# A change to a kernel

A Trainium2 kernel in Tile. Each change is traced through the code before it is run; then its result is given, and at the end why.

## The inputs

From the reference program:

~~~python
D_MODEL = 2048
BATCH = 1
SEQ = 256
DEPTH = 2
GRID_W = 64
CTX_LEN = 256
N_EVEN = (DEPTH + 1) // 2
N_ODD = DEPTH // 2
POOL_WINDOWS = (2, 4, 8, 16)
N_POOL = 4
POOL_W = D_MODEL // 2
POOL_GROUP = POOL_W // N_POOL
RWKV_W = D_MODEL // 2
RWKV_HEAD = 64
RWKV_HEADS = RWKV_W // RWKV_HEAD
LORA_W = 64
GN_EPS = 64e-5
ATT_HEADS = 16
HEAD_DIM = D_MODEL // ATT_HEADS
KV_HEADS = 4
GROUP = ATT_HEADS // KV_HEADS
ATT_W = ATT_HEADS * HEAD_DIM
KV_W = KV_HEADS * HEAD_DIM
AXIS_DIM = HEAD_DIM // 2
ROPE_THETA = 10000.0
Q_BLOCK = 128
EV_GATE_W = POOL_W + RWKV_W
EV_IN = POOL_W + 3 * RWKV_W + 4 * LORA_W + EV_GATE_W
EV_SPLITS = (POOL_W, POOL_W + RWKV_W, POOL_W + 2 * RWKV_W, POOL_W + 3 * RWKV_W,
             POOL_W + 3 * RWKV_W + 2 * LORA_W, POOL_W + 3 * RWKV_W + 4 * LORA_W)
OD_IN = ATT_W + 2 * KV_W + ATT_W
DEEPNORM_ALPHA = (2 * DEPTH) ** 0.25
DEEPNORM_BETA = (8 * DEPTH) ** -0.25
DEPTH_2 = 1
N_MEM = 256
D_MIX = D_MODEL
GROUP_W = D_MIX // 4
GLA_HEADS = 4
def setup_inputs(seed=0):
    out = dict(first_inputs(seed))
    for name, value in second_inputs(seed + 1).items():
        if name != "x":
            out[name + "_2"] = value
    return out
def setup_inputs(seed=0):
    import zlib
    import numpy as np
    out = dict(_drawn_inputs(seed))
    spreads = {}
    factors = {'c_ctx': 2.729,
     'mod_b': 8.0,
     'pool_scale': 8.0,
     'rw_mu_lora': 4.712,
     'rw_w2': 8.0,
     'rw_a0': 8.0,
     'rw_k_k': 8.0,
     'rw_k_a': 7.379,
     'rw_gn_g': 8.0,
     'rw_gn_b': 8.0,
     'q_norm_g': 8.0,
     'k_norm_g': 8.0,
     'gla_gk_b_2': 5.535,
     'gla_norm_g_2': 8.0,
     'hy_ffn_b1_2': 8.0,
     'hy_ffn_b2_2': 7.44,
     'hy_sin_freq_2': 8.0,
     'grp_norm_g_2': 4.238,
     'mem_norm_g_2': 8.0,
     'final_norm_g_2': 2.741}
    for name, (base, spread) in spreads.items():
        noise = np.random.default_rng([zlib.crc32(name.encode()), seed]).standard_normal(out[name].shape)
        drawn = base * np.exp(spread * noise) if base else spread * noise
        out[name] = __import__('jax').numpy.asarray(drawn.astype(out[name].dtype))
    for name, factor in factors.items():
        out[name] = (out[name] * factor).astype(out[name].dtype)
    return out
~~~

## The kernel

This version passes the check below. Parts that the changes do not touch are left out, as marked.

~~~python
import math
import numpy as np
import concourse.bass as bass
import concourse.tile as tile
from concourse import mybir
from concourse.bass import ds, ts
F32 = mybir.dt.float32
F32R = mybir.dt.float32r
F16 = mybir.dt.float16
BF16 = mybir.dt.bfloat16
AF = mybir.ActivationFunctionType
ALU = mybir.AluOpType
# ... lines 13 to 15 left out
MUL, ADD, SUB, MAX, MIN = ALU.mult, ALU.add, ALU.subtract, ALU.max, ALU.min
P = 128
# ... lines 18 to 20 left out
CH = 64
NCH = 8
# ... lines 23 to 116 left out
class _U:
    def __init__(u, p, d, raw, OUT):
        u.p, u.d, u.raw, u.OUT = p, d, raw, OUT
class _K:
# ... lines 121 to 123 left out
        s.tc, s.nc, s.I, s.O, s.dbg = tc, tc.nc, I, O, dbg
    def T(s, tag, shape, dt=F32, bufs=1):
        return s.pool.tile(list(shape), dt, tag=tag, name=tag, bufs=bufs)
    def PS(s, tag, shape=(128, 512), dt=F32):
        return s.psum.tile(list(shape), dt, tag=tag, name=tag, bufs=s.psb[tag])
    def dump(s, name, ap, view=lambda o: o):
        if s.dbg and name in s.O:
            s.nc.sync.dma_start(view(s.O[name]), ap)
    def wload(s, src, k, c):
        nc = s.nc
        raw = s.T("raw", [P, k, c], bufs=s.nraw)
# ... lines 135 to 142 left out
        for k0 in range(0, n, 8):
# ... lines 144 to 148 left out
    def formB(s, W, c0, toks, accs, nk=KT, sub=2):
# ... lines 150 to 160 left out
        nc, I = s.nc, s.I
# ... lines 162 to 235 left out
    def par(s, name, i, src=None):
        g, r = s.pcol[name]
        if src is None:
            return s.PT[:, g, r + i:r + i + 1]
        return src[:, r + i:r + i + 1]
    def mod_prep(s):
        nc, I = s.nc, s.I
# ... lines 243 to 245 left out
        th = s.T("cth", [32, 128])
        nc.scalar.activation(th, cr, AF.Tanh, scale=0.5)
        nc.vector.scalar_tensor_tensor(th, th, 1.0, cr, ADD, MUL)
        nc.vector.tensor_scalar(th, th, 0.5, None, MUL)
        ps = s.PS("sc")
        nc.tensor.transpose(ps[:, 0:32], th, s.ident[0:32, 0:32])
        s.S4 = s.T("S4", [P, 16, 4], F32R)
        for w in range(2):
            nc.scalar.copy(s.S4[:, :, w], ps[:, 16 * w:16 * w + 16])
            nc.vector.tensor_sub(s.S4[:, :, 2 + w], ps[:, 16 * w:16 * w + 16], s.S4[:, :, w].bitcast(F32))
        s.MOD = [s.T("MOD%d" % l, [P, 2, 16, 2]) for l in range(2)]
        s.gsc = [s.dpool.tile([2, 2048], F32, tag="g%d" % l, name="g%d" % l) for l in range(2)]
    def mod(s, l, j0, j1):
        nc, I = s.nc, s.I
        for j in range(j0, j1):
            acc = s.PS("acc")
            for kc in range(8):
                hi, lo = s.wload(I["mod_w"][l, kc * 256:(kc + 1) * 256, j * 512:(j + 1) * 512].rearrange("(k p) c -> p k c", p=P), 2, 512)
                for kk in range(2):
                    k = kc * 2 + kk
                    nc.tensor.matmul(acc[0:4], s.S4[:, k], hi[:, kk], start=k == 0, stop=False)
                    nc.tensor.matmul(acc[0:4], s.S4[:, k], lo[:, kk], start=False, stop=k == 15)
            r5 = s.T("pv0", [5, 512])
            nc.scalar.dma_start(r5[4:5], I["mod_b"][l:l + 1, j * 512:(j + 1) * 512])
            nc.vector.tensor_copy(r5[0:4], acc[0:4])
            ps = s.PS("sc")
            if j < 8:
                for q in range(4):
                    nc.tensor.matmul(ps[:, 2 * q:2 * q + 2], r5[:, q * 128:(q + 1) * 128], s.sel, start=True, stop=True)
                dst = s.MOD[l][:, j // 4, 4 * (j % 4):4 * (j % 4) + 4, :]
                src = ps[:, 0:8].rearrange("p (a b) -> p a b", b=2)
# ... lines 277 to 290 stand in the diff
            row, c = [], 0
            while c < 2048:
                tag, n = tags[pos]
                pos += 1
                xt = s.T(tag, [P, n])
                nc.sync.dma_start(xt, src[0, (t % 2) * 128:(t % 2) * 128 + 128, c:c + n])
                row += [xt[:, i * 128:(i + 1) * 128] for i in range(n // 128)]
                c += n
            toks.append(row)
        s.AH = s.T("AH", [P, 16, 512], F32R)
        s.AL = s.T("AL", [P, 16, 512], F32R)
        for k in range(16):
            ps = s.PS("sc")
            for t in range(4):
                nc.tensor.transpose(ps[:, t * 128:(t + 1) * 128], toks[t][k], s.ident)
            tmp = s.T("tb", [P, 512])
            for w in range(2):
                sl = slice(256, 512) if w == 0 else slice(0, 256)
                sh, sc = s.MOD[0][:, 0, k, w:w + 1], s.MOD[0][:, 1, k, w:w + 1]
                nc.vector.tensor_scalar(tmp[:, sl], ps[:, sl], sc, sh, MUL, ADD)
            nc.scalar.copy(s.AH[:, k], tmp)
            nc.vector.tensor_sub(s.AL[:, k], tmp, s.AH[:, k].bitcast(F32))
    def evac_pad(s, tag, acc):
        nc = s.nc
        t = s.T(tag, [P, 2, 258])
        nc.vector.memset(t[:, :, 0:1], 0.0)
        nc.vector.memset(t[:, :, 257:258], 0.0)
        nc.scalar.copy(t[:, :, 1:257], acc.rearrange("p (a b) -> p a b", a=2))
        return t
    def shift(s, out, raw, d, mu, om, rows=slice(0, 128)):
        nc = s.nc
        nb = raw[rows, :, 0:256] if d == 0 else raw[rows, :, 2:258]
        t = s.T("tb", [P, 2, 256])
        nc.scalar.activation(t[rows], nb, AF.Copy, scale=mu)
        nc.vector.scalar_tensor_tensor(out[rows].rearrange("p (a b) -> p a b", a=2), raw[rows, :, 1:257], om, t[rows], MUL, ADD)
    def l0_lora(s):
        nc, W = s.nc, s.I["ev_w_in"][0]
        tw = s.T("TW", [P, 2, 512])
        s.TW, s.TA = tw[:, 0], tw[:, 1]
        for w, out in ((0, s.TW), (1, s.TA)):
            acc = s.PS("acc")
            s.formA(W, 4096 + 128 * w, 128, s.AH, s.AL, acc)
            raw = s.evac_pad("r0", acc)
            for d in range(2):
                rows = slice(64 * d, 64 * d + 64)
                s.shift(out, raw, d, s.par("mul", w)[rows], s.par("mul", w, s.PM)[rows], rows)
        nc.scalar.activation(s.TW, s.TW, AF.Tanh)
# ... lines 338 to 359 stand in the diff
        inv = s.T("inv", [P, 256])
        nc.scalar.dma_start(inv, I["kinv"][g:g + 1, :].broadcast_to([P, 256]))
# ... lines 362 to 368 stand in the diff
            s.formA(I["ev_w_in"][0], 128 * f, 128, s.AH, s.AL, acc)
            u = s.T("pu", [P, 2, 256 + 2 * LP])
# ... lines 371 to 377 stand in the diff
                nc.vector.tensor_add(cur[:, :, 0:L - n], src[:, :, 0:L - n], src[:, :, n:L])
                n, L = 2 * n, L - n
            o = cur[:, :, LP - w // 2:LP - w // 2 + 256]
            nc.vector.tensor_tensor(o, o, inv[:, None, :].broadcast_to([P, 2, 256]), MUL)
# ... lines 382 to 398 stand in the diff
        NC, C = NCH, CH
        hs = s.hs
        v3 = lambda t: t.rearrange("p (c t) -> p c t", c=NC)
        R, K, V = s.T("rs", [P, 512]), s.T("ks", [P, 512]), s.T("vs", [P, 512])
        for n, (o, rw) in enumerate(zip((R, K, V), raw)):
            i = d * 24 + n * 8 + p
            s.shift(o, rw, d, s.par("mu", i), s.par("mu", i, s.PM))
        w2 = s.T("w2", [P, 2, 128])
# ... lines 407 to 413 stand in the diff
        nc.vector.tensor_scalar(L, L, 1.0, None, ADD)
        A = s.T("aa", [P, 512])
# ... lines 416 to 422 stand in the diff
        Wi = s.T("wi", [P, 512])
        if d == 0:
            nc.vector.memset(W65[:, :, 0:1], 1.0)
            Wc, Wp, We = W65[:, :, 1:65], W65[:, :, 0:64], W65[:, :, 64:65]
        else:
            nc.vector.memset(W65[:, :, 64:65], 1.0)
            Wc, Wp, We = W65[:, :, 0:64], W65[:, :, 1:65], W65[:, :, 0:1]
        nc.scalar.activation(Wc, v3(S2), AF.Exp, scale=-c2)
        nc.scalar.activation(Wi, S2, AF.Exp, scale=c2)
        KK = s.T("kk", [P, 512])
        nc.scalar.activation(KK, K, AF.Copy, scale=s.par("kk", p))
        sq = s.T("tb", [P, 512])
        nc.scalar.activation(sq, KK, AF.Square)
        ps = s.PS("sc")
        nc.tensor.matmul(ps, s.blk, sq, start=True, stop=True)
        rn = s.T("rn", [P, 512])
        nc.scalar.activation(rn, ps, AF.Sqrt, bias=s.eps[:, 0:1])
        nc.vector.reciprocal(rn, rn)
        nc.vector.tensor_tensor(KK, KK, rn, MUL)
        m = s.T("tb", [P, 512])
        nc.vector.tensor_scalar(m, A, s.par("ka", p, s.PH), s.par("ka", p, s.PHM), MUL, ADD)
        KP = s.T("kp", [P, 512])
        nc.vector.tensor_tensor(KP, K, m, MUL)
        rk = s.T("tb", [P, 512])
        nc.vector.scalar_tensor_tensor(rk, R, s.par("rk", p), KP, MUL, MUL)
        ps = s.PS("sc")
        nc.tensor.matmul(ps, s.blk, rk, start=True, stop=True)
        if d == 0:
            nc.vector.tensor_tensor(OUT, ps, V, MUL)
        else:
            t = s.T("tb", [P, 512])
            nc.vector.tensor_tensor(t, ps, V, MUL)
            nc.vector.tensor_tensor(OUT, OUT, t, ADD)
        STK = s.T("S8", [P, 2, NC, 2, C])
        BK = s.T("BK", [P, NC, 2, C])
        BH = s.T("BH", [P, NC, 2, C])
        for h in range(2):
            nc.vector.tensor_tensor(STK[hs[h], h, :, 0, :], v3(KK)[hs[h]], Wp[hs[h]], MUL)
            nc.vector.tensor_tensor(STK[hs[h], h, :, 1, :], v3(R)[hs[h]], Wc[hs[h]], MUL)
        nc.vector.scalar_tensor_tensor(KK, A, 1.0, KK, ADD, MUL)
        nc.vector.scalar_tensor_tensor(BK[:, :, 0, :], v3(KK), -0.5, v3(Wi), MUL, MUL)
# ... lines 464 to 470 stand in the diff
        hs, osd = s.hs, s.osd
        fl = lambda t: t.rearrange("p c a t -> p c (a t)")
        UV = s.T("UV", [P, 2, NC, C])
        ZV = s.T("ZV", [P, 2, NC, C])
        BT = s.T("BT", [P, 2, NC, C])
        for g in range(2):
            cs = slice(4 * g, 4 * g + 4)
            ps = s.PS("sc", (P, 4, 128))
            for c in range(4):
                nc.tensor.transpose(ps[:, c], fl(BH)[:, 4 * g + c], s.ident)
            nc.scalar.copy(BT[:, :, cs, :].rearrange("p h c k -> p c h k"), ps.rearrange("p c (h k) -> p c h k", h=2))
        ps = s.PS("sc", (P, 4, 128))
        for c in range(4):
            nc.tensor.transpose(ps[:, c], V[:, c * 128:(c + 1) * 128], s.ident)
        pv = ps.rearrange("p c (h v) -> p c h v", h=2)
        for q in range(2):
# ... lines 487 to 493 stand in the diff
            for g in range(2):
                cs = slice(4 * g, 4 * g + 4)
                ps = s.PS("sc", (P, 4, 128))
                for c in range(4):
                    cc = 4 * g + c
                    nc.tensor.matmul(ps[:, c], fl(BK)[hs[h], cc], STK[hs[h], h, cc].rearrange("p a t -> p (a t)"), start=True, stop=True)
                bc = lambda a: a[:, None, :].broadcast_to([64, 4, a.shape[1]])
                nc.vector.tensor_tensor(AT[hs[h], cs, :], ps[0:64, :, 0:64], bc(mk[0:64, 0:64]), MUL)
                nc.vector.tensor_tensor(STK[osd[h], h, cs].rearrange("p c a t -> p c (a t)"), ps[64:128], bc(mk[64:128]), MUL)
                nc.vector.tensor_tensor(AB[:, h, cs, :], ps[0:64, :, 64:128], bc(mk[0:64, 64:128]), MUL)
        u.UV, u.ZV, u.BT, u.AT, u.AB = UV, ZV, BT, AT, AB
    def wkv_inv(s, u):
        nc, d, AT = s.nc, u.d, u.AT
        NC, C = NCH, CH
        hs = s.hs
        AT16 = s.T("at16", [P, NC, C], F16)
        nc.scalar.copy(AT16, AT)
        T16, Y16 = s.T("t16", [P, NC, C], F16), s.T("y16", [P, NC, C], F16)
        X16 = s.T("x16", [P, NC, C], F16)
        b8 = lambda a: a[:, None, :].broadcast_to([P, NC, C])
        def units(ps, l, r):
            for h in range(2):
                for c in range(NC):
                    nc.tensor.matmul(ps[hs[h], c], l(hs[h], c), r(hs[h], c), start=True, stop=True)
        ps = s.PS("iv", (P, NC, C))
        units(ps, lambda q, c: AT16[q, c], lambda q, c: s.id16[q])
        nc.vector.tensor_tensor(T16, ps, b8(s.lv[d][0]), MUL)
# ... lines 521 to 527 stand in the diff
            nc.vector.tensor_tensor(X16, px, b8(s.lv[d][l]), MUL)
            pt = s.PS("iv", (P, NC, C))
            units(pt, lambda q, c: Y16[q, c], lambda q, c: X16[q, c])
            py = s.PS("iv", (P, NC, C))
            units(py, lambda q, c: X16[q, c], lambda q, c: Y16[q, c])
            nc.vector.tensor_tensor(T16 if l < 5 else T32, pt, T16, ADD)
            nc.vector.tensor_tensor(Y16 if l < 5 else Y32, py, Y16, ADD)
        for it in range(2):
            dt = F16 if it == 0 else BF16
            Yc = s.T("y16", [P, NC, C], dt)
            nc.scalar.copy(Yc, Y32)
            E = s.T("x16", [P, NC, C], dt)
            D = s.T("tb", [P, NC, C])
            nc.vector.tensor_tensor(D, b8(s.id64), T32, SUB)
            pe = s.PS("iv", (P, NC, C))
            units(pe, lambda q, c: AT[q, c], lambda q, c: T32[q, c])
            nc.vector.tensor_tensor(E, pe, D, ADD)
            py = s.PS("iv", (P, NC, C))
            units(py, lambda q, c: E[q, c], lambda q, c: Yc[q, c])
            if it == 0:
                pt = s.PS("iv", (P, NC, C))
                units(pt, lambda q, c: Yc[q, c], lambda q, c: E[q, c])
                nc.vector.tensor_tensor(T32, pt, T32, ADD)
            nc.vector.tensor_tensor(Y32, py, Y32, ADD)
        u.Y32 = Y32
    def wkv_chain(s, u):
        nc, d = s.nc, u.d
        C = CH
        hs = s.hs
        UV, ZV, BT, AB, STK, We, Y32 = u.UV, u.ZV, u.BT, u.AB, u.STK, u.We, u.Y32
        order = list(range(8)) if d == 0 else [3, 2, 1, 0, 7, 6, 5, 4]
        for h in range(2):
            nc.vector.memset(ZV[hs[h], h, order[0], :], 0.0)
        YB = s.PS("yb")
        for n, c in enumerate(order):
            pr = s.PS("ch")
            for h in range(2):
                nc.tensor.matmul(pr[hs[h], 0:64], STK[:, h, c, 0, :], ZV[:, h, c, :], start=True, stop=True)
            R1 = s.T("R1", [P, 64], bufs=2)
            nc.scalar.copy(R1, pr[:, 0:64])
            for h in range(2):
                nc.tensor.matmul(pr[hs[h], 64:128], Y32[hs[h], c], R1[hs[h]], start=True, stop=True)
            nc.scalar.copy(UV[0:64, 0, c, :], pr[0:64, 64:128])
            nc.vector.tensor_copy(UV[0:64, 1, c, :], pr[64:128, 64:128])
            if n < 7:
                for h in range(2):
                    nc.tensor.matmul(pr[hs[h], 192:256], BT[:, h, c, :], UV[:, h, c, :], start=True, stop=True)
                for h in range(2):
                    nc.vector.scalar_tensor_tensor(ZV[hs[h], h, order[n + 1], :], ZV[hs[h], h, c, :], We[hs[h], c], pr[hs[h], 192:256], MUL, ADD)
            for h in range(2):
                o = YB[hs[h], c * C:(c + 1) * C]
                nc.tensor.matmul(o, UV[0:64, h, c, :], AB[:, h, c, :], start=True, stop=False)
                nc.tensor.matmul(o, ZV[:, h, c, :], STK[:, h, c, 1, :], start=False, stop=True)
# ... lines 581 to 587 stand in the diff
        nc.tensor.matmul(ps, s.blk, YS, start=True, stop=True)
        nc.vector.scalar_tensor_tensor(YS, ps, -1.0 / 64, YS, MUL, ADD)
        sq = s.T("tb", [P, 512])
        nc.scalar.activation(sq, YS, AF.Square)
        ps = s.PS("sc")
        nc.tensor.matmul(ps, s.blk, sq, start=True, stop=True)
        rn = s.T("rn", [P, 512])
        nc.scalar.activation(rn, ps, AF.Sqrt, bias=s.eps[:, 1:2], scale=1.0 / 64)
        nc.vector.reciprocal(rn, rn)
        nc.vector.tensor_tensor(YS, YS, rn, MUL)
        nc.vector.tensor_scalar(YS, YS, s.par("gng", d * 8 + p), s.par("gnb", d * 8 + p), MUL, ADD)
# ... lines 599 to 626 stand in the diff
    def layer_norm_rows(s, pieces):
        nc = s.nc
        st = s.T("bn", [P, 4, 6], bufs=2)
        for n in range(4):
            nc.vector.bn_stats(st[:, n], pieces[n])
        mv = s.T("mv", [P, 3], bufs=2)
# ... lines 633 to 636 left out
    def affine_rows(s, l, rows):
        nc, I = s.nc, s.I
        for n in range(4):
            g, b = s.T("rn", [P, 512]), s.T("cat", [P, 512])
# ... lines 641 to 645 left out
    def toT(s, rows, dst, scale, bias):
        nc = s.nc
        for k in range(0, 16, 2):
            ps = s.PS("sc", (P, 2, 256))
            for kk in range(2):
                for t in range(2):
                    nc.tensor.transpose(ps[:, kk, t * 128:(t + 1) * 128], rows[t][(k + kk) // 4][:, ((k + kk) % 4) * 128:((k + kk) % 4 + 1) * 128], s.ident)
            if bias is None:
                for kk in range(2):
                    nc.scalar.activation(dst[:, 0, k + kk], ps[:, kk], AF.Copy, scale=scale(k + kk))
                    nc.vector.scalar_tensor_tensor(dst[:, 1, k + kk], ps[:, kk], scale(k + kk), dst[:, 0, k + kk].bitcast(F32), MUL, SUB)
            else:
                tmp = s.T("tb", [P, 2, 256])
                for kk in range(2):
                    nc.vector.tensor_scalar(tmp[:, kk], ps[:, kk], scale(k + kk), bias(k + kk), MUL, ADD)
                nc.scalar.copy(dst[:, 0, k:k + 2], tmp)
# ... lines 662 to 664 left out
    def split(s, dst, f, src):
        s.nc.scalar.copy(dst[:, 0, f], src)
        s.nc.vector.tensor_sub(dst[:, 1, f], src, dst[:, 0, f].bitcast(F32))
    def l0_out(s):
        nc, I = s.nc, s.I
# ... lines 670 to 676 stand in the diff
        Z = [[], [], [], []]
        for t, tags in enumerate(((("UV", 2), ("ZV", 2)), (("BT", 2), ("rs", 1), ("ks", 1)), (("S8", 4),), (("BK", 2), ("BH", 2)))):
            for tag, n in tags:
                z = s.T(tag, [P, n * 512])
                c = len(Z[t]) * 512
                src = I["ctx"] if t < 2 else I["x"]
                nc.sync.dma_start(z, src[0, (t % 2) * 128:(t % 2) * 128 + 128, c:c + n * 512])
                Z[t] += [z[:, i * 512:(i + 1) * 512] for i in range(n)]
# ... lines 685 to 691 stand in the diff
                tmp = s.T("tb", [P, 512])
                nc.vector.tensor_tensor(tmp, accs[t], gb[1 if t < 2 else 0], MUL)
                nc.vector.scalar_tensor_tensor(Z[t][n], Z[t][n], ALPHA, tmp, MUL, ADD)
        gb1 = s.T("gb1", [P, 2, 2, 16])
        g0, r0 = s.pcol["lng"]
        b0, q0 = s.pcol["lnb"]
        for w in range(2):
            sc, sh = s.MOD[1][:, 1, :, w], s.MOD[1][:, 0, :, w]
            nc.vector.tensor_tensor(gb1[:, w, 0], s.PT[:, g0, r0:r0 + 16], sc, MUL)
            nc.vector.tensor_tensor(gb1[:, w, 1], s.PT[:, b0, q0:q0 + 16], sc, MUL)
            nc.vector.tensor_tensor(gb1[:, w, 1], gb1[:, w, 1], sh, ADD)
# ... lines 703 to 710 left out
        for t in range(2):
            for n in range(4):
                s.dump("x1", s.X[t][n], lambda o: o[t * 128:(t + 1) * 128, n * 512:(n + 1) * 512])
    def rope_tables(s, g, tc, tsn):
        nc, I = s.nc, s.I
        C, S = s.T(tc, [P, 2, 128]), s.T(tsn, [P, 2, 128])
        nc.scalar.dma_start(C, I["krope"][0].rearrange("(t p) d -> p t d", p=P))
        nc.scalar.dma_start(S, I["krope"][1].rearrange("(t p) d -> p t d", p=P))
        gb, gsw = s.T("kp", [P, 128]), s.T("rn", [P, 2, 2, 32])
# ... lines 720 to 748 left out
    def l1(s):
        nc, I = s.nc, s.I
        W = I["od_w_in"][0]
# ... lines 752 to 758 left out
        s.formB(W, 2048, tk, accs)
        KTs = [s.T("UV", [P, 2, 512]), s.T("ZV", [P, 2, 512])]
        for t in range(4):
            r = s.head_rstd(accs[t])
            kn = s.T("kp", [P, 512])
            nc.vector.tensor_tensor(h4(kn), h4(accs[t]), r[:, :, None].broadcast_to([P, 4, 128]), MUL)
            kr = s.T("kk", [P, 512])
# ... lines 766 to 770 left out
            for h in range(4):
                nc.tensor.transpose(ps[:, h], kr[:, h * 128:(h + 1) * 128], s.ident)
            for h in range(2):
# ... lines 774 to 780 stand in the diff
        CAT = s.T("AL", [P, 2, 16, 256], F32R)
        for j in range(4):
            accs = [s.PS("acc"), s.PS("acc")]
            s.formB(W, 512 * j, tk, accs)
            qT = s.T("BT", [P, 4, 256])
            rq = []
            for t in range(2):
                r = s.head_rstd(accs[t])
                nc.vector.tensor_scalar(r, r, 128.0 ** -0.5, None, MUL)
                rq.append(r)
                qr = s.T("kk", [P, 512])
# ... lines 792 to 795 left out
                nc.scalar.copy(qT[:, :, t * 128:(t + 1) * 128], ps)
            for h in range(4):
                f = 4 * j + h
                acc = s.PS("acc")
                s.formA(W, 3072 + 128 * f, 128, s.HL[:, 0], s.HL[:, 1], acc[:, 0:256])
                sg = s.T("sg", [P, 256])
                th = s.T("cat", [P, 256])
                nc.scalar.activation(th, acc[:, 0:256], AF.Tanh, scale=0.5)
                nc.vector.scalar_tensor_tensor(sg, th, 1.0, acc[:, 0:256], ADD, MUL)
# ... lines 805 to 836 left out
    def proj_ln(s, W, CAT):
        nc = s.nc
        for n in range(4):
            accs = [s.PS("acc"), s.PS("acc")]
            s.formB(W, n * 512, s.toks(CAT), accs)
            gb = s.T("pv0", [P, 512])
# ... lines 843 to 850 left out
    def proj_add(s, W, CAT, nk=KT):
# ... lines 852 to 858 left out
    def rms_rows(s, rows):
        nc = s.nc
        out = []
        for t, pc in enumerate(rows):
            ss = s.T("sm4", [P, 4], bufs=4)
# ... lines 864 to 871 left out
    def rms_T(s, rows, par, i0, dst):
        nc = s.nc
        rs = s.rms_rows(rows)
# ... lines 875 to 885 left out
    def mem_kv(s):
        nc, I = s.nc, s.I
# ... lines 888 to 895 left out
        rs = s.rms_rows(rows)
# ... lines 897 to 903 left out
    def mem_k(s, f):
        nc = s.nc
        acc = s.PS("acc")
        s.formA(s.I["w_xkv_2"][0], 128 * f, 128, s.MT[:, 0], s.MT[:, 1], acc[:, 0:256])
        o = s.T("op", [P, 256], bufs=2)
        nc.scalar.copy(o, acc[:, 0:256])
        nc.scalar.dma_start(s.kTd[f], o)
# ... lines 911 to 931 left out
    def hy_filters(s):
        nc, I = s.nc, s.I
# ... lines 934 to 944 left out
        for l, (w, x, b) in enumerate(((w1[0:33], ft, 0), (w2, None, 1))):
            ps = s.PS("ch")
            nc.tensor.matmul(ps[0:64, 0:256], w, x if l == 0 else hh[0], start=True, stop=True)
            h = s.T("pu" if l == 0 else "pv0", [64, 256])
            nc.vector.tensor_scalar(h, ps[0:64, 0:256], pr[:, b:b + 1], pr[:, 2:3], ADD, MUL)
            s.sin(h, 64)
            hh.append(h)
        s.Fd = s.dpool.tile([2, 5, P, 512], F32, tag="Fd", name="Fd")
# ... lines 953 to 955 left out
        for o in range(2):
            hs = []
            for d, tag in ((0, "BT"), (1, "TW")):
                c0 = (2 * o + d) * 512
                w3 = s.T("sg", [64, 512])
                nc.scalar.dma_start(w3, I["hy_ffn_w3_2"][0, :, c0:c0 + 512])
                dc = s.T("cat", [P, 512])
# ... lines 963 to 965 left out
                for t in range(2):
                    wn = s.T("tb", [P, 512])
                    nc.scalar.activation(wn, dc, AF.Exp, scale=tm[:, t:t + 1])
# ... lines 969 to 971 left out
                hs.append(h)
            tiles = []
            for m in range(4):
                ps = s.PS("iv")
# ... lines 976 to 982 stand in the diff
            nc.scalar.copy(ap, tiles[0])
            nc.vector.tensor_copy(ap[0:1], tiles[2][0:1])
            nc.vector.memset(tiles[2][0:1], 0.0)
            for m, t in enumerate(tiles + [ap]):
                nc.scalar.dma_start(s.Fd[o, m], t)
    def conv3(s, out, pad, name, f, nf):
        nc = s.nc
        nc.scalar.activation(out, pad[:, 0:256], AF.Copy, scale=s.par(name, f))
        nc.vector.scalar_tensor_tensor(out, pad[:, 1:257], s.par(name, nf + f), out, MUL, ADD)
        nc.vector.scalar_tensor_tensor(out, pad[:, 2:258], s.par(name, 2 * nf + f), out, MUL, ADD)
    def colsA(s, c0, m=128):
        acc = s.PS("acc")
        s.formA(s.I["w_in_2"][0], c0, m, s.H[:, 0], s.H[:, 1], acc[0:m, 0:256])
        return acc[0:m, 0:256]
    def group_rms(s, Y, gname, gi, f0):
        nc = s.nc
        ps = s.PS("ch")
        for i in range(4):
            sq = s.T("cat", [P, 256])
# ... lines 1002 to 1006 left out
        for i in range(4):
            g = s.par(gname, gi + i)
            nc.scalar.activation(s.MIX[:, 0, f0 + i], Y[:, i], AF.Copy, scale=g)
            nc.vector.scalar_tensor_tensor(s.MIX[:, 1, f0 + i], Y[:, i], g, s.MIX[:, 0, f0 + i].bitcast(F32), MUL, SUB)
            s.dump("mix", s.MIX[:, 0, f0 + i].bitcast(F32), lambda o: o[f0 + i])
    def hyena(s):
        nc, I = s.nc, s.I
        outs = []
        for b, tag in enumerate(("UV", "ZV", "BT")):
            o = s.T(tag, [P, 4, 256])
            for i in range(4):
                acc = s.colsA(2080 + 512 * b + 128 * i)
                u = s.T("pu", [P, 258])
                nc.vector.memset(u[:, 0:1], 0.0)
                nc.vector.memset(u[:, 257:258], 0.0)
                nc.scalar.copy(u[:, 1:257], acc)
                s.conv3(o[:, i], u, "hcv", 4 * b + i, 12)
            outs.append(o)
# ... lines 1025 to 1028 left out
        for q, tag in enumerate(("kk", "kp")):
            di = s.T(tag, [P, 2, 256])
            nc.sync.dma_start(di, I["kidft"][q * 256:(q + 1) * 256].rearrange("(m p) t -> p m t", p=P))
# ... lines 1032 to 1038 stand in the diff
            zt = [s.T(tag, [P, 512]) for tag in ("wi", "aa")]
            for t in range(2):
                ps = s.PS("sc", (P, 4, 128))
                for i in range(4):
                    nc.tensor.transpose(ps[:, i], Z[:, i, t * 128:(t + 1) * 128], s.ident)
                nc.scalar.copy(zt[t], ps.rearrange("p i c -> p (i c)"))
            Yf = []
            for m in range(2):
# ... lines 1047 to 1052 left out
                yr, yi = s.T("r0" if m == 0 else "k0", [P, 512]), s.T("v0" if m == 0 else "w65", [P, 512])
                tmp = s.T("tb", [P, 512])
# ... lines 1055 to 1058 left out
                tmp = s.T("tb", [P, 512])
                nc.vector.tensor_tensor(tmp, zi, A2, MUL)
                nc.vector.tensor_tensor(yi, yi, tmp, ADD)
                Yf.append((yr, yi))
# ... lines 1063 to 1071 left out
        nc, I = s.nc, s.I
# ... lines 1073 to 1109 left out
    def gla(s):
        nc, I = s.nc, s.I
        hs = [slice(0, 64), slice(64, 128)]
        acc = s.colsA(1536, 32)
        lr = s.T("pu", [32, 256])
        nc.scalar.copy(lr, acc)
        gw = s.T("pw", [32, 2, 256])
# ... lines 1117 to 1119 left out
        Q, K = s.T("r0", [P, 2, 256]), s.T("k0", [P, 2, 256])
        for t in range(2):
# ... lines 1122 to 1124 left out
            nc.scalar.copy(K[:, t], acc)
        accs = [s.PS("acc"), s.PS("acc")]
        s.formB(I["w_in_2"][0], 512, s.toks(s.H), accs)
        V = [s.T(tag, [P, 512]) for tag in ("rs", "ks")]
        for t in range(2):
            nc.scalar.copy(V[t], accs[t])
        SG = s.T("BT", [P, 4, 256])
        for h in range(4):
            acc = s.colsA(1024 + 128 * h)
            th = s.T("cat", [P, 256])
            nc.scalar.activation(th, acc, AF.Tanh, scale=0.5)
            nc.vector.scalar_tensor_tensor(SG[:, h], th, 1.0, acc, ADD, MUL)
# ... lines 1137 to 1143 stand in the diff
                ps = s.PS("ch")
                nc.tensor.matmul(ps[:, 0:256], gw[:, d, t * 128:(t + 1) * 128], lr, start=True, stop=True)
                z = s.T("wi", [P, 256])
                nc.vector.tensor_scalar(z, ps[:, 0:256], s.par("gkb", 2 * d + t), None, ADD)
                e = s.T("aa", [P, 256])
                nc.scalar.activation(e, z, AF.Abs)
                nc.scalar.activation(e, e, AF.Exp, scale=-1.0)
# ... lines 1151 to 1153 left out
                b = s.T("kk", [P, 256])
# ... lines 1155 to 1160 left out
                qe = s.T(qe_tags[d, t], [P, 2, 256])
                nc.scalar.activation(qe[:, 0], b, AF.Exp)
                nc.vector.tensor_tensor(qe[:, 0], qe[:, 0], Q[:, t], MUL)
                x = s.T("tb", [P, 256])
                nc.vector.tensor_tensor(r4(x), b4, bc(ref), SUB)
                qh, kh = s.T("kp", [P, 2, 256]), None
                nc.scalar.activation(qh[:, 0], x, AF.Exp)
                nc.scalar.activation(qh[:, 1], x, AF.Exp, scale=-1.0)
                nc.vector.tensor_tensor(qh[:, 0], qh[:, 0], Q[:, t], MUL)
                nc.vector.tensor_tensor(qh[:, 1], qh[:, 1], K[:, t], MUL)
                x = s.T("tb", [P, 256])
# ... lines 1172 to 1178 left out
                nc.scalar.copy(kT, ps[:, :, 0:128])
                dk = s.T("sm4", [P, 4], bufs=4)
                nc.scalar.activation(dk, last.rearrange("p c o -> p (c o)"), AF.Exp)
                mk = s.m2[d][:, 64:128] if d == 0 else s.m2[d][:, 0:64]
                for h in range(2):
# ... lines 1184 to 1186 left out
                        nc.tensor.matmul(ps[hs[c % 2], c // 2, 0:64], qh[hs[h], 1, cs], qh[hs[h], 0, cs], start=True, stop=True)
                    for q in range(2):
                        dst = PTm[hs[q], 2 * t + h, :, q * 64:(q + 1) * 64]
# ... lines 1190 to 1196 stand in the diff
                    pu = s.PS("yb")
                    for h in range(2):
                        rows = hs[c % 2]
                        nc.tensor.matmul(pu[hs[h], 0:128], kT[rows, c // 2, h * 64:(h + 1) * 64], V[c // 2][rows, (2 * t + h) * 128:(2 * t + h + 1) * 128], start=True, stop=True)
                    if n == 0:
                        nc.vector.tensor_copy(SS[:, 0], pu[:, 0:128])
                    else:
                        nc.vector.scalar_tensor_tensor(SS[:, n], SS[:, n - 1], dk[:, c:c + 1], pu[:, 0:128], MUL, ADD)
                QE[d, t], ST[d, t] = qe, SS
        O = s.T("UV", [P, 4, 256])
        for hd in range(4):
            t, h = hd // 2, hd % 2
            po = s.PS("ch")
            for m in range(2):
                nc.tensor.matmul(po[:, m * 128:(m + 1) * 128], V[m][:, hd * 128:(hd + 1) * 128], PTm[:, hd, m, :], start=True, stop=False)
                lst = []
                for c in (2 * m, 2 * m + 1):
                    if c > 0:
                        lst.append((0, c, c - 1))
                    if c < 3:
                        lst.append((1, c, 2 - c))
                for n, (d, c, i) in enumerate(lst):
                    cs = slice(c * 64, (c + 1) * 64)
                    nc.tensor.matmul(po[:, cs], ST[d, t][hs[h], i, :], QE[d, t][hs[h], 0, cs], start=False, stop=n == len(lst) - 1)
            nc.scalar.copy(O[:, hd], po[:, 0:256])
        for hd in range(4):
            sq = s.T("cat", [P, 256])
# ... lines 1224 to 1233 left out
    def cross(s):
        nc, I = s.nc, s.I
        CAT = s.T("AL", [P, 2, 16, 256], F32R)
        for h in range(4):
            q = s.T("UV", [P, 4, 256])
            for i in range(4):
                acc = s.PS("acc")
                s.formA(I["w_xq_2"][0], (4 * h + i) * 128, 128, s.H[:, 0], s.H[:, 1], acc[:, 0:256])
                nc.scalar.copy(q[:, i], acc[:, 0:256])
# ... lines 1243 to 1246 left out
            PTt = s.T("w65", [P, 2, 256])
            for t in range(2):
# ... lines 1249 to 1255 left out
                nc.scalar.copy(PTt[:, :, t * 128:(t + 1) * 128], pt[:, :, 0:128])
            for i in range(4):
# ... lines 1258 to 1261 left out
                nc.scalar.copy(CAT[:, 0, f], po[:, 0:256])
                nc.vector.tensor_sub(CAT[:, 1, f], po[:, 0:256], CAT[:, 0, f].bitcast(F32))
        s.proj_add(I["w_xo_2"][0], CAT)
    def swiglu(s):
# ... lines 1266 to 1272 stand in the diff
                break
            tl = s.T(tag, [P, n, 2, 256], F32R, bufs=2 if tag == "op" else 1)
            hid += [tl[:, i] for i in range(n)]
        for f in range(44):
            ag, au = s.PS("acc"), s.PS("iv")
            s.formA(W, 128 * f, 128, s.H[:, 0], s.H[:, 1], ag[:, 0:256])
            s.formA(W, 5632 + 128 * f, 128, s.H[:, 0], s.H[:, 1], au[:, 0:256])
            th = s.T("cat", [P, 256])
            nc.scalar.activation(th, ag[:, 0:256], AF.Tanh, scale=0.5)
            nc.vector.scalar_tensor_tensor(th, th, 1.0, ag[:, 0:256], ADD, MUL)
            hh = s.T("tb", [P, 256])
            nc.vector.scalar_tensor_tensor(hh, th, 0.5, au[:, 0:256], MUL, MUL)
            nc.scalar.copy(hid[f][:, 0], hh)
# ... lines 1286 to 1288 left out
    def block2(s):
        nc, I = s.nc, s.I
# ... lines 1291 to 1307 left out
        rs = s.rms_rows(s.X)
        for n in range(4):
            g = s.T("cat", [P, 512])
            nc.sync.dma_start(g, I["final_norm_g_2"][n * 512:(n + 1) * 512].rearrange("(o f) -> o f", o=1).broadcast_to([P, 512]))
            for t in range(2):
                nc.vector.scalar_tensor_tensor(s.X[t][n], s.X[t][n], rs[t], g, MUL, MUL)
                nc.sync.dma_start(s.O["out"][0, t * 128:(t + 1) * 128, n * 512:(n + 1) * 512], s.X[t][n])
    def xdump(s, name):
        for t in range(2):
            for n in range(4):
                s.dump(name, s.X[t][n], lambda o: o[t * 128:(t + 1) * 128, n * 512:(n + 1) * 512])
# ... lines 1319 to 1341 stand in the diff
        s.block2()
_INS = list(_SHAPES)
def kernel(**inputs):
# ... lines 1345 to 1349 left out
    I = {n: nc.dram_tensor(n, a.shape, F32, kind="ExternalInput").ap() for n, a in arrays.items()}
# ... lines 1351 to 1355 left out
~~~

## The check

Each version is built for the chip and then run in the instruction-level simulator with its race detector on. The run must end, and the outputs must be finite and agree with the reference within bounds. A version can fail by a data race, a semaphore race, a deadlock, NaN or inf, wrong values, a read of memory that it has not written, or a refusal by the build. The simulator fills memory that was never written with NaN and refuses most reads of bytes that still belong to an earlier tile. Tile gives a tile its slot at its first write; tiles of one tag take their slots in the order in which the code first writes them, while other ready work may be reordered; a deadlock over slots is found when the kernel is built. The race detector takes semaphore waits and drains, with what follows from them, as order. Queue order serves between TensorE's matmuls and transposes, except in the row-tile case below; on another engine it does not order a compute instruction's write after an earlier compute instruction's read, whatever the distance. It also counts as data races, when nothing orders them, two engines on one PSUM bank and 32-partition quadrant, reads included; two matmuls from different row tiles of one tiling mode into one bank and quadrant; and two Pool instructions in which different Q7 cores both read or both write the same 16 partitions, the cores being counted from each operand's start partition. A wait on an engine's compute instruction covers its earlier compute instructions. Most reads of SBUF or PSUM bytes last written under another tensor's name are refused, padding included.

## Change 1, to the kernel above

~~~diff
--- before.py
+++ after.py
@@ -277,14 +277,14 @@
                 nc.vector.tensor_scalar(dst, src, 1.0 if j >= 4 else 0.0, None, ADD)
             else:
                 nc.tensor.matmul(ps[0:2], s.sel, r5, start=True, stop=True)
-                gr = s.T("pv1", [2, 512])
+                gr = s.T("pu", [2, 512])
                 nc.vector.tensor_copy(gr, ps[0:2])
                 nc.scalar.dma_start(s.gsc[l][:, (j - 8) * 512:(j - 7) * 512], gr)
     def l0_h(s):
         nc, I = s.nc, s.I
         toks = []
         tags = [("S8", 2048), ("BK", 1024), ("BH", 1024), ("UV", 1024), ("ZV", 1024)]
-        tags += [(t, 512) for t in ("r0", "k0", "v0", "rs", "ks", "vs", "sl", "ss")]
+        tags += [(t, 512) for t in ("r0", "k0", "v0", "rs", "ks", "vs", "AT", "ss")]
         pos = 0
         for t in range(4):
             src = I["ctx"] if t < 2 else I["x"]
@@ -338,22 +338,40 @@
         s.dump("TW", s.TW)
         s.dump("TA", s.TA)
     def l0_rkv(s, p):
-        W = s.I["ev_w_in"][0]
-        out = []
-        for w, tag in enumerate(("r0", "k0", "v0")):
+        nc, W = s.nc, s.I["ev_w_in"][0]
+        for w in range(3):
             acc = s.PS("acc")
             s.formA(W, 1024 * (w + 1) + 128 * p, 128, s.AH, s.AL, acc)
-            out.append(s.evac_pad(tag, acc))
+            o = s.T("ev", [P, 512], bufs=2)
+            nc.scalar.copy(o, acc)
+            nc.scalar.dma_start(s.rkvT[p][w], o)
+    def l0_raw(s, p):
+        nc, out = s.nc, []
+        for w, tag in enumerate(("r0", "k0", "v0")):
+            t = s.T(tag, [P, 2, 258])
+            nc.vector.memset(t[:, :, 0:1], 0.0)
+            nc.vector.memset(t[:, :, 257:258], 0.0)
+            nc.sync.dma_start(t[:, :, 1:257], s.rkvT[p][w].rearrange("p (a b) -> p a b", a=2))
+            out.append(t)
         return out
     def silu_gate(s, f):
         nc = s.nc
         acc = s.PS("acc")
         s.formA(s.I["ev_w_in"][0], 4352 + 128 * f, 128, s.AH, s.AL, acc)
-        sg = s.T("sg", [P, 512], bufs=1)
-        th = s.T("tb", [P, 512])
+        sg = s.T("ev", [P, 512], bufs=2)
+        th = s.T("tg", [P, 512])
         nc.scalar.activation(th, acc, AF.Tanh, scale=0.5)
         nc.vector.scalar_tensor_tensor(sg, th, 1.0, acc, ADD, MUL)
-        return sg
+        nc.scalar.dma_start(s.sgT[f], sg)
+    def cat_out(s, f, src, scale):
+        nc = s.nc
+        sg = s.T("sg", [P, 512])
+        nc.sync.dma_start(sg, s.sgT[f])
+        if scale is not None:
+            nc.vector.tensor_scalar(src, src, scale, None, MUL)
+        nc.vector.scalar_tensor_tensor(sg, src, 0.5, sg, MUL, MUL)
+        nc.scalar.dma_start(s.catT[f], sg)
+        s.dump("cat", sg, lambda o: o[f])
     def l0_pool(s, g):
         nc, I = s.nc, s.I
         w = 2 << g
@@ -362,7 +380,7 @@
         pw = s.T("pw", [P, 2, 256])
         nc.scalar.dma_start(pw, I["pool_w"][0, g].rearrange("(k p) c -> p k c", p=P))
         pooled = []
-        LP = 16
+        LP = 8
         for h in range(2):
             f = 2 * g + h
             acc = s.PS("acc")
@@ -371,7 +389,7 @@
             nc.vector.memset(u[:, :, 0:LP], 0.0)
             nc.vector.memset(u[:, :, LP + 256:], 0.0)
             nc.scalar.copy(u[:, :, LP:LP + 256], acc.rearrange("p (a b) -> p a b", a=2))
-            cur = s.T("pv%d" % h, [P, 2, 256 + 2 * LP])
+            cur = s.T(("pv0", "cat")[h], [P, 2, 256 + 2 * LP])
             n, L = 1, 256 + 2 * LP
             while n < w:
                 src = u if n == 1 else cur
@@ -382,17 +400,12 @@
             nc.vector.tensor_sub(o, o, u[:, :, LP:LP + 256])
             pooled.append(o)
         for h in range(2):
-            f = 2 * g + h
             ps = s.PS("sc")
             for k in range(2):
                 nc.tensor.matmul(ps.rearrange("p (a b) -> p a b", a=2), pw[:, k, h * 128:(h + 1) * 128], pooled[k], start=k == 0, stop=k == 1)
-            sg = s.silu_gate(f)
-            t = s.T("tb", [P, 512])
-            nc.vector.tensor_scalar(t, ps, s.par("ps", f), 0.5, MUL, MUL)
-            cat = s.T("cat", [P, 512])
-            nc.vector.tensor_tensor(cat, t, sg, MUL)
-            nc.scalar.dma_start(s.catT[f], cat)
-            s.dump("cat", cat, lambda o: o[f])
+            t = s.T("tg", [P, 512])
+            nc.scalar.copy(t, ps)
+            s.cat_out(2 * g + h, t, s.par("ps", 2 * g + h))
     def wkv_prep(s, u):
         nc, I, p, d, raw, OUT = s.nc, s.I, u.p, u.d, u.raw, u.OUT
         c2 = 0.5 * CDEC
@@ -407,7 +420,7 @@
         r = slice(64 * d, 64 * d + 64)
         nc.scalar.dma_start(w2[r, 0], I["rw_w2"][0, d, :, p * 128:(p + 1) * 128])
         nc.scalar.dma_start(w2[r, 1], I["rw_a2"][0, d, :, p * 128:(p + 1) * 128])
-        L = s.T("sl", [P, 512])
+        L = s.T("ss", [P, 512])
         ps = s.PS("sc")
         nc.tensor.matmul(ps, w2[r, 0], s.TW[r], start=True, stop=True)
         nc.scalar.activation(L, ps, AF.Tanh, bias=s.par("w0", d * 8 + p, s.PH), scale=0.5)
@@ -416,7 +429,7 @@
         ps = s.PS("sc")
         nc.tensor.matmul(ps, w2[r, 1], s.TA[r], start=True, stop=True)
         nc.scalar.activation(A, ps, AF.Tanh, bias=s.par("a0", d * 8 + p, s.PH), scale=0.5)
-        S2 = s.T("ss", [P, 512])
+        S2 = L
         rv = (lambda t: t) if d == 0 else (lambda t: t[:, ::-1])
         nc.vector.tensor_tensor_scan(rv(S2), s.rm, rv(L), 0.0, MUL, ADD)
         W65 = s.T("w65", [P, NC, 65])
@@ -464,7 +477,9 @@
         nc.vector.tensor_tensor(BK[:, :, 1, :], v3(KP), v3(Wi), MUL)
         fl = lambda t: t.rearrange("p c a t -> p c (a t)")
         nc.vector.tensor_tensor(fl(BH), fl(BK), We.broadcast_to([P, NC, 2 * C]), MUL)
-        u.STK, u.BK, u.BH, u.We, u.V = STK, BK, BH, We, V
+        u.We = s.T("We", [P, NC, 1], bufs=2)
+        nc.vector.tensor_copy(u.We, We)
+        u.STK, u.BK, u.BH, u.V = STK, BK, BH, V
     def wkv_score(s, u):
         nc, d, STK, BK, BH, V = s.nc, u.d, u.STK, u.BK, u.BH, u.V
         NC, C = NCH, CH
@@ -487,7 +502,7 @@
             nc.scalar.copy(UV[64:128, :, q::2, :].rearrange("p h c v -> p c h v"), pv[hs[q]])
             for h in range(2):
                 nc.scalar.copy(ZV[osd[h], h, q::2, :], pv[hs[q], :, h])
-        AT = s.T("kk", [P, NC, C])
+        AT = s.T("AT", [P, NC, C])
         AB = s.T("BH", [64, 2, NC, C])
         mk = s.m2[d]
         for h in range(2):
@@ -521,7 +536,7 @@
         nc.vector.tensor_tensor(T16, T16, b8(s.id16), ADD)
         nc.vector.tensor_tensor(Y16, AT16, b8(s.lvT[d]), MUL)
         nc.vector.tensor_tensor(Y16, Y16, b8(s.id16), ADD)
-        T32, Y32 = s.T("wi", [P, NC, C]), s.T("aa", [P, NC, C])
+        T32, Y32 = s.T("T32", [P, NC, C]), s.T("Y32", [P, NC, C])
         for l in range(1, 6):
             px = s.PS("iv", (P, NC, C))
             units(px, lambda q, c: AT16[q, c], lambda q, c: T16[q, c])
@@ -581,7 +596,7 @@
         u.YB = YB
     def wkv_read(s, u):
         nc, p, d, OUT, YB = s.nc, u.p, u.d, u.OUT, u.YB
-        YS = s.T("ss", [P, 512])
+        YS = s.T("YS", [P, 512])
         nc.scalar.copy(YS, YB)
         s.dump("wkvy%d" % d, YS, lambda o: o[p])
         ps = s.PS("sc")
@@ -599,28 +614,42 @@
         nc.vector.tensor_tensor(OUT, OUT, YS, ADD)
     def l0(s):
         nc = s.nc
-        s.catT = s.dpool.tile([16, P, 512], F32, tag="catT", name="catT")
+        dt = lambda n, sh: s.dpool.tile(sh, F32, tag=n, name=n)
+        s.catT, s.sgT = [[dt("%s%d" % (n, f), [P, 512]) for f in range(16)] for n in ("catT", "sgT")]
+        s.rkvT = [[dt("rkv%d_%d" % (p, w), [P, 512]) for w in range(3)] for p in range(8)]
+        fill = [lambda p=p: s.l0_rkv(p) for p in range(1, 8)]
+        gate = [lambda f=f: s.silu_gate(f) for f in (8, 9, 0, 1, 10, 11, 2, 3, 12, 13, 4, 5, 14, 15, 6, 7)]
+        pool = [lambda g=g: s.l0_pool(g) for g in range(4)]
+        mod = [lambda j=j: s.mod(0, j, j + 1) for j in range(8, 12)] + [lambda j=j: s.mod(1, j, j + 1) for j in range(12)]
+        rest = []
+        for i in range(16):
+            rest += gate[i:i + 1] + mod[i:i + 1]
+            if i % 4 == 3:
+                rest.append(lambda i=i: s.l0_pool(i // 4))
         s.l0_lora()
-        raw = s.l0_rkv(0)
-        for p in range(8):
-            OUT = s.T("op", [P, 512], bufs=2)
-            for d in range(2):
-                u = _U(p, d, raw, OUT)
-                s.wkv_prep(u)
-                s.wkv_score(u)
-                s.wkv_inv(u)
-                s.wkv_chain(u)
-                s.wkv_read(u)
-            sg = s.silu_gate(8 + p)
-            s.dump("ro", OUT, lambda o: o[p])
-            cat = s.T("cat", [P, 512])
-            nc.vector.scalar_tensor_tensor(cat, OUT, 0.5, sg, MUL, MUL)
-            nc.scalar.dma_start(s.catT[8 + p], cat)
-            s.dump("cat", cat, lambda o: o[8 + p])
-            if p < 7:
-                raw = s.l0_rkv(p + 1)
-            if p % 2 == 1:
-                s.l0_pool(p // 2)
+        s.l0_rkv(0)
+        units = [(p, d) for p in range(8) for d in range(2)]
+        def prep(n):
+            p, d = units[n]
+            if d == 0:
+                s.raw, s.OUT = s.l0_raw(p), s.T("op", [P, 512], bufs=2)
+            u = _U(p, d, s.raw, s.OUT)
+            s.wkv_prep(u)
+            return u
+        cur = prep(0)
+        for n, (p, d) in enumerate(units):
+            s.wkv_score(cur)
+            s.wkv_inv(cur)
+            s.wkv_chain(cur)
+            s.wkv_read(cur)
+            if d == 1:
+                s.cat_out(8 + p, cur.OUT, None)
+            if n % 2 == 0 and fill:
+                fill.pop(0)()
+            for _ in range((len(rest) + 15 - n) // (16 - n)):
+                rest.pop(0)()
+            if n < 15:
+                cur = prep(n + 1)
     def rstd(s, out, src, eps, scale):
         s.nc.scalar.activation(out, src, AF.Sqrt, bias=s.eps[0:src.shape[0], eps:eps + 1], scale=scale)
         s.nc.vector.reciprocal(out, out)
@@ -670,7 +699,8 @@
         AH, AL = s.T("AH", [P, 16, 512], F32R), s.T("AL", [P, 16, 512], F32R)
         for k in range(0, 16, 2):
             raw = s.T("raw", [P, 2, 512], bufs=s.nraw)
-            nc.sync.dma_start(raw, s.catT[k:k + 2].rearrange("k p c -> p k c"))
+            for q in range(2):
+                nc.sync.dma_start(raw[:, q], s.catT[k + q])
             nc.scalar.copy(AH[:, k:k + 2], raw)
             nc.vector.tensor_sub(AL[:, k:k + 2], raw, AH[:, k:k + 2].bitcast(F32))
         tk = [(lambda k, t=t: (AH[:, k, t * 128:(t + 1) * 128], AL[:, k, t * 128:(t + 1) * 128])) for t in range(4)]
@@ -685,7 +715,7 @@
         for n in range(4):
             accs = [s.PS("acc"), s.PS("acc"), s.PS("iv"), s.PS("iv")]
             s.formB(I["ev_w_out"][0], n * 512, tk, accs)
-            gb = [s.T("pv%d" % w, [P, 512]) for w in range(2)]
+            gb = [s.T(("pv0", "pu")[w], [P, 512]) for w in range(2)]
             for w in range(2):
                 nc.scalar.dma_start(gb[w], s.gsc[0][w:w + 1, n * 512:(n + 1) * 512].broadcast_to([P, 512]))
             for t in range(4):
@@ -774,7 +804,7 @@
                 nc.scalar.copy(KTs[h][:, :, t * 128:(t + 1) * 128], ps[:, 2 * h:2 * h + 2])
         accs = [s.PS("acc"), s.PS("acc"), s.PS("iv"), s.PS("iv")]
         s.formB(W, 2560, tk, accs)
-        V = [s.T(tag, [P, 512]) for tag in ("rs", "ks", "vs", "sl")]
+        V = [s.T(tag, [P, 512]) for tag in ("rs", "ks", "vs", "AT")]
         for t in range(4):
             nc.scalar.copy(V[t], accs[t])
         tk = s.toks(s.HL)
@@ -976,7 +1006,7 @@
                 for i in range(4):
                     d, t = i // 2, i % 2
                     nc.tensor.matmul(ps, D[d][:, t, m * 128:(m + 1) * 128], hs[d][:, t], start=i == 0, stop=i == 3)
-                ft_ = s.T(("rs", "ks", "vs", "sl")[m], [P, 512])
+                ft_ = s.T(("rs", "ks", "vs", "AT")[m], [P, 512])
                 nc.scalar.copy(ft_, ps)
                 tiles.append(ft_)
             ap = s.T("ss", [P, 512])
@@ -1032,7 +1062,7 @@
             Di += [di[:, 0], di[:, 1]]
         for o in range(2):
             F = []
-            for m, tag in enumerate(("rs", "ks", "vs", "sl", "ss")):
+            for m, tag in enumerate(("rs", "ks", "vs", "AT", "ss")):
                 ft = s.T(tag, [P, 512])
                 nc.sync.dma_start(ft, s.Fd[o, m])
                 F.append(ft)
@@ -1137,7 +1167,7 @@
         PTm = s.T("ZV", [P, 4, 2, 128])
         nc.vector.memset(PTm, 0.0)
         QE, ST = {}, {}
-        qe_tags = {(0, 0): "vs", (0, 1): "sl", (1, 0): "ss", (1, 1): "w65"}
+        qe_tags = {(0, 0): "vs", (0, 1): "AT", (1, 0): "ss", (1, 1): "w65"}
         for d in range(2):
             rv = (lambda a: a) if d == 0 else (lambda a: a[:, ::-1])
             for t in range(2):
@@ -1190,7 +1220,7 @@
                         m_ = s.T("cat", [P, 2, 64])
                         nc.vector.tensor_tensor(m_[hs[q]], ps[hs[q], :, 0:64], mk[hs[q], None, :].broadcast_to([64, 2, 64]), MUL)
                         nc.vector.tensor_tensor(dst, dst, m_[hs[q]], ADD)
-                SS = s.T(("v0", "sg", "pv0", "pv1")[2 * d + t], [P, 3, 128])
+                SS = s.T(("v0", "sg", "pv0", "T32")[2 * d + t], [P, 3, 128])
                 order = [0, 1, 2, 3] if d == 0 else [3, 2, 1, 0]
                 for n in range(3):
                     c = order[n]
@@ -1266,7 +1296,7 @@
         nc, I = s.nc, s.I
         W = I["w_gate_up_2"][0]
         slots = [("AL", 16), ("UV", 2), ("ZV", 2), ("BT", 2), ("TW", 2)]
-        slots += [(t, 1) for t in ("r0", "k0", "v0", "rs", "ks", "vs", "sl", "ss", "w65", "wi", "aa", "kk", "kp", "pu", "pv0", "pv1", "sg", "pw", "op", "op")]
+        slots += [(t, 1) for t in ("r0", "k0", "v0", "rs", "ks", "vs", "AT", "ss", "w65", "wi", "aa", "kk", "kp", "pu", "pv0", "T32", "sg", "pw", "op", "op")]
         hid = []
         for tag, n in slots:
             if len(hid) >= 44:
@@ -1319,23 +1349,20 @@
 def build(tc, I, O, dbg=False, upto=99):
     nc = tc.nc
     s = _K(tc, I, O, dbg)
-    s.nraw = 4
+    s.nraw = 3
     s.psb = {"acc": 2, "sc": 2, "iv": 2, "ch": 1, "yb": 1}
     with tc.tile_pool(name="sb", bufs=1) as s.pool, tc.tile_pool(name="ps", bufs=1, space=PSUM) as s.psum, \
             tc.tile_pool(name="dr", bufs=1, space=DRAM) as s.dpool:
         s.setup()
         s.mod_prep()
+        s.mod(0, 0, 8)
+        s.l0_h()
+        s.l0()
         s.mem_kv()
-        for j in range(8):
-            s.mod(0, j, j + 1)
-            s.mem_k(2 * j)
-            s.mem_k(2 * j + 1)
+        for j in range(16):
+            s.mem_k(j)
         for n in range(4):
             s.mem_v(n)
-        s.l0_h()
-        s.l0()
-        s.mod(0, 8, 12)
-        s.mod(1, 0, 12)
         s.hy_filters()
         s.l0_out()
         s.l1()
~~~

### Trace

1. Hunks in order.
   - `mod`: `gr` moves from tag `pv1` to `pu`.
   - `l0_h`: tag `sl` becomes `AT`.
   - `l0_rkv` now spills through `ev` (2 slots) to DRAM `rkvT`. `l0_raw` reloads into `r0/k0/v0`. `silu_gate` spills to `sgT` using `tg`. `cat_out` is new, on `sg`.
   - `l0_pool`: LP goes 16 to 8, `cur` uses `pv0`/`cat`, and the tail goes through `cat_out`.
   - `wkv_prep`: `L` takes tag `ss`, `S2 = L`, and `u.We` becomes a copy with 2 slots.
   - New tags: `AT` for scores, `T32`/`Y32` for the inverse, `YS` for the read.
   - `l0`: DRAM lists, `fill` and `rest` queues, a new unit loop.
   - `l0_out`: two DMAs per raw tile; `gb` uses `pv0`/`pu`.
   - Later users of `sl`/`pv1` are renamed to `AT`/`T32`.
   - `build`: `nraw` 4 to 3; `mem_kv`, `mem_k`, `mem_v` move after `l0`; the late `mod` calls move into `l0`.

2. Does every `cat_out` follow its gate? `rest` holds 16 gates, 16 mods and 4 pools, 36 in all. The pop count is `(len(rest) + 15 - n) // (16 - n)`.
   - n=0: 51//16 = 3, giving gate 8, mod, gate 9.
   - n=1: `cat_out(8)` runs before the pops, and gate 8 is already done; then mod, gate 0, mod.
   - n=2: gate 1, mod, pool 0, whose gates 0 and 1 precede it.
   - n=3: `cat_out(9)`, done at n=0; pops gate 10, mod, gate 11.
   - From n=4, two pops each. Pool 1 falls at n=6 after gates 2 (n=4) and 3 (n=5); gates 12 and 13 at n=7 and 8; gates 4 and 5 at n=9 and 10; pool 2 and gate 14 at n=11; gate 15 at n=12.
   - `cat_out(14)` at n=13 and `cat_out(15)` at n=15 find their gates written.
   - Gates 6 and 7 fall at n=13 and 14; n=15 pops the last mod and pool 3.

   All 36 are consumed, and every `sgT[f]` is written before it is read.

3. Is `rkvT[p]` written before `l0_raw(p)`? `s.l0_rkv(0)` precedes `prep(0)`. At even n one fill is popped: n=0 gives p=1, read by `prep(2)` issued at the end of n=1; n=12 gives p=7, read by `prep(14)` at the end of n=13. Seven fills, seven even units used. The lambdas bind `p=p`, `f=f`, `j=j`, `i=i`, so no late binding.

4. Are the reloaded bytes complete? `l0_raw` memsets columns 0 and 257 and loads `t[:, :, 1:257]`; `shift` reads 0:256, 1:257 and 2:258, all within 0..257. The DRAM tile is [128,512], viewed as [128,2,256], matching the destination. Neither DMA touches PSUM: `ev` is SBUF, filled by `nc.scalar.copy(o, acc)`.

5. Could slots deadlock? For a one-slot tag, that needs an older tile to be used at or after a newer one's first write in code order.
   - `r0/k0/v0`: replaced at the prep with d=0, after the old p's second prep; fills and rest use none of them.
   - `vs` (u.V), `S8`, `BK`, `w65`: the next prep is issued after chain and read of the current unit.
   - `BH`: `AB` takes the tag after the BT transposes have read the prep's `BH`.
   - `pv0`, `pu`, `cat`: in a pool, `u` of h=0 is last read by `tensor_sub` before h=1 writes its own; `pooled[0]` sits in `pv0`, `pooled[1]` in `cat`, and `cat_out` writes no tile of these tags. No mod runs inside a pool.
   - `tg`: `t` is finished in `cat_out` before the next `t`; no `silu_gate` lies between.
   - `op`: two slots, `OUT` read by `cat_out` before the next allocation.

   No old use follows a new first write.

6. Does LP=8 still hold width 16? The row is 272 long. For w=16 the adds write 271, 269, 265, then 257 columns; `o` is columns 0:256. The last output needs u up to 255+15 = 270, below 272; padding is zero for 0:8 and 264:272. The window t-8..t+7 is kept. For w=2, `o` starts at 7. Values unchanged.

7. Is the in-place scan safe? `S2 = L` gives `tensor_tensor_scan(rv(S2), s.rm, rv(L), ...)`, output and second input on identical addresses in the same direction for both d. Partial overlap is the hazard the Trainium skill ties to VectorE's two-port modes; here the overlap is exact and each element is read at the position it is written. After the scan only `Wc` and `Wi` use the sum, and no later printed line needs the unsummed `L`.

8. Is the `We` copy right? `We` is [128,8,1], copied after its use in the `BH` product; `wkv_chain` takes `We[hs[h], c]`, a [64,1] scalar. Two slots, one live unit. It is SBUF on VectorE, legal.

9. Is the gate arithmetic equal? Before: ps·par·0.5·sg. Now `t` = ps copied, times par, then `(src*0.5)*sg`. For the wkv half, `OUT*0.5*sg` as before. `l0_out` loads `catT[k+q]` [128,512] into `raw[:, q]`; all 16 are written by pools (0–7) and units (8–15).

10. Moved blocks. `MOD[0]` needs j 0..7 before `l0_h`: `s.mod(0, 0, 8)` does that. `gsc[0]` (j 8..11) and `MOD[1]` come from the 16 mods, before `l0_out`. `mem_k`/`mem_v` follow `mem_kv` and use `s.MT`; the body of `mem_kv` is left out, but after `l0` all its tiles are finished in code order.

11. Renamed tags later. `AT` is 512 words, enough for V, filter tiles and `qe` [2,256]; `T32` holds `SS` of 384 words and a swiglu tile of 512. The swiglu list keeps its count. PSUM stays 2+2+2+1+1 = 8 banks.

12. Space. Added: `ev` 4 KiB, `tg`, `AT`, `T32`, `Y32`, `YS` 10 KiB, `We` small. Removed: `sl` 2 KiB, `pv1` 2.25 KiB, one `raw` slot 4 KiB (2×512 words); `pu` and `pv0` shrink by 128 bytes and `cat` grows by 128. Net is about +6 KiB. The total cannot be formed, since setup and the hi/lo weight tiles are left out.

13. Weighing: orders, slots and values close. The riskiest new access is `cat_out`'s read of `sgT[8+p]`, closed by the gate order in step 2; what remains open is the unseen space total. The forecast is a pass.

Verdict before the run: it passes the check (chance of passing: 82 in 100).

### Result

The version passed the check.

## Why change 1 passed

A near version produced NaN or inf:

~~~text
NonfiniteError: sgT0_1065 has 65536 nan elements, 100%
~~~

From that version to this one:

~~~diff
--- before.py
+++ after.py
@@ -619,5 +619,5 @@
         s.rkvT = [[dt("rkv%d_%d" % (p, w), [P, 512]) for w in range(3)] for p in range(8)]
         fill = [lambda p=p: s.l0_rkv(p) for p in range(1, 8)]
-        gate = [lambda f=f: s.silu_gate(f) for f in list(range(8, 16)) + list(range(8))]
+        gate = [lambda f=f: s.silu_gate(f) for f in (8, 9, 0, 1, 10, 11, 2, 3, 12, 13, 4, 5, 14, 15, 6, 7)]
         pool = [lambda g=g: s.l0_pool(g) for g in range(4)]
         mod = [lambda j=j: s.mod(0, j, j + 1) for j in range(8, 12)] + [lambda j=j: s.mod(1, j, j + 1) for j in range(12)]
~~~

The change splits each gate from its use. `silu_gate(f)` writes `s.sgT[f]` by DMA, and `cat_out(f, ...)` later loads it. The code issues the two from different places, so a load issued before the store reads DRAM that nothing has written. That rule follows from the code and the check; Tile can only order a load behind a store already traced.

The weakest place is the pools. `rest` puts `l0_pool(i // 4)` after every fourth gate, and pool g loads `sgT[2g]` and `sgT[2g+1]`. The order `(8, 9, 0, 1, 10, 11, 2, 3, ...)` therefore puts two pool gates into each group of four. Pool 0 comes at n=2, after gate 0 at n=1 and gate 1 earlier in n=2. The wkv gates also hold: gate 8 is popped at n=0 and `cat_out(8)` is called at n=1.

The near version listed `list(range(8, 16)) + list(range(8))`. Pop counts stay the same, so only gates 8 to 11 precede pool 0, and gate 0, ninth in the list, is popped at n=7. The message says `sgT0_1065` has 65536 nan elements, 100%; 128 × 512 is 65536, the whole tile. By the same count pools 1 and 2 would also have read too early (not run separately).

On a chip. No chip run of this version is shown, and a pass in the simulator leaves that open.

The trace in hindsight. The forecast was right. Step 2 decided it: it ran the pop formula and set every gate before its reader, the very property the near version lacks. Recounted, pops are 3 at n=0 to 3 and 2 at n=4 to 15, which is 36. Step 6's widths 271, 269, 265, 257 and step 12's net of about +6 KiB (about 5.6) also stand. Step 13 misplaced the risk: it named the read of `sgT[8+p]`, which holds in the near version too, while the reads that fail there are the pools' of `sgT[0]` to `sgT[5]`; step 2 had covered both.

Step 10 leaned on the left-out body of `mem_kv`, and step 12 could not total the space because setup and weight tiles are not printed. The pass settles both for the build and simulator.

To carry over. When a producer and its consumer are split through a DRAM tile and issued from separate work queues, expand the queue's pop counts and check for each index that the store is issued before the load.
